# A change to a kernel

A Trainium2 kernel in Tile. Each change is traced through the code before it is run; then its result is given, and at the end why.

## The inputs

From the reference program:

~~~python
D_MODEL = 1024
BATCH = 1
SEQ = 256
DEPTH = 2
N_MEM = 256
EPS = 1e-6
A_WIDTH = D_MODEL // 2
A_CONV = 3
B_HEADS = 8
B_HEAD_DIM = D_MODEL // (2 * B_HEADS)
DILATED_PATTERN = ((128, 1), (512, 4), (2048, 16))
C_HEADS = 8
C_HEAD_DIM = D_MODEL // C_HEADS
C_CONV = 4
C_CHUNK = 64
X_HEADS = 4
X_HEAD_DIM = 64
D_FF = 2816
N_EXPERTS = 8
TOP_K = 2
D_FF_EXPERT = D_FF // 2
N_EVEN = (DEPTH + 1) // 2
N_ODD = DEPTH // 2
N_META = 16
BLOCK = 128
D_INNER = 2 * D_MODEL
SSD_HEAD_DIM = 64
SSD_HEADS = D_INNER // SSD_HEAD_DIM
SSD_GROUPS = 8
SSD_HEADS_PER_GROUP = SSD_HEADS // SSD_GROUPS
SSD_STATE = 128
CONV_WIDTH = 4
CONV_DIM = D_INNER + 2 * SSD_GROUPS * SSD_STATE
ATTN_HEAD_DIM = 64
ATTN_Q_HEADS = D_MODEL // ATTN_HEAD_DIM
ATTN_KV_HEADS = ATTN_Q_HEADS // 4
ATTN_REP = ATTN_Q_HEADS // ATTN_KV_HEADS
D_ATTN = ATTN_Q_HEADS * ATTN_HEAD_DIM
D_KV = ATTN_KV_HEADS * ATTN_HEAD_DIM
WINDOW = 128
ROPE_THETA = 10000.0
N_BRANCH = 2
D_FF_2 = 4 * D_MODEL
def setup_inputs(seed=0):
    out = dict(first_inputs(seed))
    for name, value in second_inputs(seed + 1).items():
        if name != "x":
            out[name + "_2"] = value
    return out
def setup_inputs(seed=0):
    import zlib
    import numpy as np
    out = dict(_drawn_inputs(seed))
    spreads = {}
    factors = {'norm_xattn': 8.0,
     'ev_k_norm': 2.894,
     'xa_q_norm': 2.935,
     'norm1_g_2': 3.955,
     'b_gate_2': 8.0,
     'conv_b_2': 8.0,
     'd_skip_2': 64.0,
     'ssd_norm_g_2': 5.996,
     'q_norm_g_2': 8.0,
     'k_norm_g_2': 8.0,
     'sinks_2': 26.243,
     'norm2_g_2': 2.953}
    for name, (base, spread) in spreads.items():
        noise = np.random.default_rng([zlib.crc32(name.encode()), seed]).standard_normal(out[name].shape)
        drawn = base * np.exp(spread * noise) if base else spread * noise
        out[name] = jnp.asarray(drawn.astype(out[name].dtype))
    for name, factor in factors.items():
        out[name] = (out[name] * factor).astype(out[name].dtype)
    return out
~~~

## The kernel

This version passes the check below. Parts that the changes do not touch are left out, as marked.

~~~python
import numpy as np
import concourse.bass as bass
from concourse import mybir
F32 = mybir.dt.float32
F32R = mybir.dt.float32r
AF = mybir.ActivationFunctionType
ALU = mybir.AluOpType
AX = mybir.AxisListType
P = 128
D = 1024
T1 = 256
META = 16
T2 = 272
EPS = 1e-6
BIG = 1e30
WCOLS = 2048
COMMON = {
    "acc": (T2, 1), "sq": (T2, 2), "hn": (T2, 2), "rb": (T2, 1), "hsq": (T2, 2), "cv": (T2, 2), "sth": (T2, 2),
    "W": (512, 2), "rsv": (72, 3), "rtok": (4, 2), "hst": (24, 4), "den": (16, 2), "am": (16, 6), "gain2": (1, 4),
    "xt": (2 * T2, 24),
}
RINGS_A = {
    "xe": (2 * T2, 4), "tA": (T2, 3), "tB": (T2, 3), "tC": (T2, 3), "yv": (T2, 2), "L": (T2, 12), "KV": (2 * T2, 5), "xk": (2 * T2, 2),
    "oa": (P, 2),
}
RINGS_B = {
    "yv": (T2, 2), "L": (T1, 16), "lv": (7 * P, 1), "B": (512, 12), "vp": (T1, 4), "on": (T1, 4), "vn": (T1, 4),
    "S": (P, 4), "kd": (P, 4), "oa": (P, 4), "jk": (P, 1),
# ... lines 29 to 35 stand in the diff
    "xe": (2 * T2, 8), "tA": (T2, 2), "tB": (T2, 2), "tC": (256, 1), "yv": (256, 2), "L": (T2, 15), "KV": (2 * T2, 3),
    "mask": (432, 1), "vb": (256, 1), "E": (1024, 2), "q0": (P, 2), "dt": (96, 6), "ac": (384, 1),
# ... lines 38 to 43 stand in the diff
BV = [(0, 72), (72, 72), (144, 128)]
def _tiles(w, cols, c):
# ... lines 46 to 65 left out
class Pack:
    def __init__(self):
        self.parts, self.off, self.n = [], {}, 0
    def add(self, name, a):
# ... lines 70 to 72 left out
        self.parts.append(a)
# ... lines 74 to 94 left out
    p.add("before", np.tile((e[None, :] < e[:, None]).reshape(1, 64), (P, 1)))
# ... lines 96 to 104 left out
    p.rope = np.concatenate([cos.T[i % 32], sin.T[i % 32] * sign[:, None].astype(np.float32)], axis=1)
# ... lines 106 to 108 left out
    add = np.where(ok, 0.0, -BIG).astype(np.float32)
# ... lines 110 to 194 left out
class Net:
    def __init__(self, tc, A, soff, coff, ctx, first):
        self.tc, self.nc, self.A = tc, tc.nc, A
# ... lines 198 to 207 left out
        self.uid, self.loads, self.rings = 0, 0, {}
# ... lines 209 to 214 left out
        self.first = self.load(first, 8)
# ... lines 216 to 221 left out
    def use(self, rings, pool):
        for tag, (words, bufs) in rings.items():
            self.rings[tag] = (pool, words, bufs)
# ... lines 225 to 230 left out
    def wt(self, shape, tag):
        pool, words, bufs = self.rings[tag]
        self.uid += 1
        t = pool.tile([P, words], F32, name=f"{tag}_{self.uid}", tag=tag, bufs=bufs)
        n = int(np.prod(shape[1:]))
        v = t[:shape[0], :n]
        if len(shape) == 3:
            v = v.rearrange("p (a b) -> p a b", b=shape[2])
        elif len(shape) == 4:
            v = v.rearrange("p (a b c) -> p a b c", b=shape[2], c=shape[3])
        return v
    def xt(self, tag="xt"):
        pool, words, bufs = self.rings[tag]
        self.uid += 1
        return pool.tile([P, 2, T2], F32R, name=f"{tag}_{self.uid}", tag=tag, bufs=bufs)
# ... lines 246 to 251 left out
    def load(self, ap, kt):
# ... lines 253 to 255 left out
        out = []
        step = kt if n <= WCOLS // 2 else (kt + 1) // 2
# ... lines 258 to 264 stand in the diff
            self.nc.sync.dma_start(raw, ap[:, k0 * c:k0 * c + m])
            out.append((m // c, c, raw))
        return out
    def weights(self, ap, kt):
        nc = self.nc
        out = []
        for t, c, raw in ap if isinstance(ap, list) else self.load(ap, kt):
            self.uid += 1
            hi = self.whi.tile([P, WCOLS // 2], F32R, name=f"whi_{self.uid}", tag="whi")
            lo = self.wlo.tile([P, WCOLS // 2], F32R, name=f"wlo_{self.uid}", tag="wlo")
# ... lines 275 to 278 left out
    def mm3(self, out, wh, wl, x, t0, t1, start, stop):
        mm = self.nc.tensor.matmul
# ... lines 281 to 287 stand in the diff
            wk = self.weights(ap, kt)
            cols = [(s, min(P, wk[0][0].shape[1] - s)) for s in range(0, wk[0][0].shape[1], P)]
            for group in [cols] if fresh else [[c] for c in cols]:
                ps = [self.mm()[:w, :t1 - t0] for s, w in group]
                for k, (wh, wl) in enumerate(wk):
                    for p, (s, w) in zip(ps, group):
                        self.mm3(p, wh[:, s:s + w], wl[:, s:s + w], X[k], t0, t1, k == 0, k == kt - 1)
# ... lines 295 to 300 stand in the diff
        kt = len(X)
        for j, ap in enumerate(aps):
            wk = self.weights(ap, kt)
            c = wk[0][0].shape[1]
            for b, (o, n) in enumerate(blocks):
# ... lines 306 to 311 left out
                evac(j, b, ps)
    def split(self, dst, src, scale=None):
        nc = self.nc
        if scale is None:
            nc.scalar.activation(dst[:, 0], src, AF.Copy)
            nc.vector.tensor_tensor(out=dst[:, 1], in0=src, in1=dst[:, 0], op=ALU.subtract)
        else:
            nc.scalar.activation(dst[:, 0], src, AF.Copy, scale=scale)
            nc.vector.scalar_tensor_tensor(out=dst[:, 1], in0=src, scalar=scale, in1=dst[:, 0],
                                           op0=ALU.mult, op1=ALU.subtract)
    def rsqrt(self, out, in_, scale, n, eps=EPS):
        nc = self.nc
        V = nc.vector
        t = self.wt([P, 3, n], "rsv")
        v, a, y = (t[:, i, :] for i in range(3))
        V.tensor_scalar(out=v, in0=in_, scalar1=scale, scalar2=eps, op0=ALU.mult, op1=ALU.add)
# ... lines 328 to 331 left out
        V.tensor_scalar(out=y.bitcast(I32), in0=v.bitcast(I32), scalar1=1, scalar2=None, op0=ALU.logical_shift_right)
        V.tensor_scalar(out=y.bitcast(I32), in0=y.bitcast(I32), scalar1=-1.0, scalar2=float(0x5f3759df),
# ... lines 334 to 338 left out
    def rms(self, src, gain, T, blocks, pre, both=None, rb=None):
        nc = self.nc
        X = [self.xt() for _ in range(8)]
        if pre is None:
            ss = [self.sm()[:, :1] for _ in blocks]
# ... lines 344 to 388 left out
    def head_stats(self, sqs, blocks, scale, row=None):
        nc = self.nc
        nh, nb = 2 * len(sqs), len(blocks)
        ps = self.sm()
# ... lines 393 to 401 left out
        V = nc.vector
        p3 = ps[:, :nb * nh].rearrange("p (b h) -> p b h", b=nb)
        bc = row[:, :nb].unsqueeze(2).to_broadcast((P, nb, nh))
        V.tensor_tensor(out=r3, in0=p3, in1=bc, op=ALU.mult)
        V.tensor_tensor(out=r3, in0=r3, in1=bc, op=ALU.mult)
        self.rsqrt(r, r, scale, nb * nh)
        V.tensor_tensor(out=r3, in0=r3, in1=bc, op=ALU.mult)
# ... lines 409 to 411 left out
        ps = self.sm()
# ... lines 413 to 431 left out
    def hv(self, t0=META):
        return [self.h[:, k, t0:] for k in range(8)]
    def residual(self, t0=META):
        def evac(m, ps):
# ... lines 436 to 440 left out
    def even_mixer(self):
        nc, A = self.nc, self.A
        X, rb, r = self.rms(self.hv(), self.S("norm_mix0"), T1, B1, pre=False)
# ... lines 444 to 454 left out
        self.first = None
# ... lines 456 to 461 left out
        cnt, add = (self.wt([P, 2, 256], "KV") for _ in range(2))
# ... lines 463 to 467 left out
        V = [self.wt([P, 512], "KV") for _ in range(2)]
# ... lines 469 to 471 left out
        Y = [self.xt() for _ in range(8)]
# ... lines 473 to 510 left out
        st = {}
# ... lines 512 to 532 left out
    def cross_kv(self, l):
        nc, A = self.nc, self.A
# ... lines 535 to 539 left out
        X, _, _ = self.rms(mem, self.S(f"norm_mem{l}"), T1, B1, pre=True)
# ... lines 541 to 561 left out
    def cross(self, l, kv):
        nc, A = self.nc, self.A
        k, v = kv
        X, _, r = self.rms(self.hv(), self.S(f"norm_xattn{l}"), T1, B1, pre=None)
        q = [self.xt() for _ in range(2)]
        sqs = []
        def qev(m, ps):
# ... lines 569 to 575 left out
        Y = [self.xt() for _ in range(2)]
        for b in range(2):
            for j in range(2):
                o = self.wt([P, P], "oa")
                first = None
                for u in range(2):
# ... lines 582 to 595 left out
                    first = tp if first is None else first
# ... lines 597 to 609 left out
    def swiglu(self):
        nc, A = self.nc, self.A
        X, rb, _ = self.rms(self.hv(), self.S("norm_ffn0"), T1, B1, pre=False)
        st = {}
# ... lines 614 to 635 left out
        V = nc.vector
        t = self.wt([P, 4, n], "W")
        a, s, s2, p = (t[:, i, :] for i in range(4))
        V.scalar_tensor_tensor(out=a, in0=x, scalar=-1.0, in1=x, op0=ALU.mult, op1=ALU.max)
        nc.scalar.activation(s, a, AF.Exp, scale=-1.0)
        V.tensor_scalar(out=a, in0=s, scalar1=2.0, scalar2=None, op0=ALU.add)
        V.reciprocal(a, a)
        V.tensor_tensor(out=s, in0=s, in1=a, op=ALU.mult)
        V.tensor_tensor(out=s2, in0=s, in1=s, op=ALU.mult)
        V.tensor_scalar(out=p, in0=s2, scalar1=1.0 / 17, scalar2=None, op0=ALU.mult)
        for c in (15, 13, 11, 9, 7, 5, 3):
            V.scalar_tensor_tensor(out=p, in0=p, scalar=1.0 / c, in1=s2, op0=ALU.add, op1=ALU.mult)
        V.scalar_tensor_tensor(out=p, in0=p, scalar=1.0, in1=s, op0=ALU.add, op1=ALU.mult)
        V.tensor_scalar(out=a, in0=x, scalar1=0.0, scalar2=None, op0=ALU.max)
        V.scalar_tensor_tensor(out=out, in0=p, scalar=2.0, in1=a, op0=ALU.mult, op1=ALU.add)
    def conv(self, ps, w, n, bias=None):
# ... lines 652 to 664 left out
        nc.scalar.activation(th, x, AF.Tanh, scale=0.5)
        nc.vector.scalar_tensor_tensor(out=out, in0=th, scalar=1.0, in1=x, op0=ALU.add, op1=ALU.mult)
    def delta_mixer(self):
        nc, A = self.nc, self.A
        V, G, mm = nc.vector, nc.gpsimd, nc.tensor.matmul
        rb = self.wt([P, T2], "rb")[:, :T1]
        Xu, X, r = self.rms(self.hv(), self.S("norm_mix1"), T1, B1, pre=False, both=[], rb=rb)
        gates = [None] * 8
        def gate(m, ps):
# ... lines 674 to 690 left out
        V.tensor_scalar(out=beta, in0=beta, scalar1=0.5, scalar2=0.5, op0=ALU.mult, op1=ALU.add)
        V.tensor_tensor(out=tmp, in0=tp[:, :, 8:16], in1=self.S("oddtb").unsqueeze(1).to_broadcast((P, 2, 8)), op=ALU.add)
# ... lines 693 to 695 left out
        V.scalar_tensor_tensor(out=g, in0=g, scalar=-1.0, in1=ea.unsqueeze(1).to_broadcast((P, 2, 8)),
                               op0=ALU.mult, op1=ALU.mult)
# ... lines 698 to 702 left out
        V.tensor_scalar(out=sc[:, 3, :], in0=cs[:, 0:16], scalar1=-1.0, scalar2=None, op0=ALU.mult)
        nc.scalar.activation(sc[:, 4, :], sc[:, 2, :], AF.Exp)
        V.tensor_scalar(out=sc[:, 5, :], in0=sc[:, 4, :], scalar1=-1.0, scalar2=None, op0=ALU.mult)
        V.tensor_tensor(out=dl[:, 0, :], in0=cs[:, 16:24], in1=gc[:, 0, :], op=ALU.subtract)
        nc.scalar.activation(dl[:, 0, :], dl[:, 0, :], AF.Exp)
        og = self.wt([P, 1], "dog")
        V.tensor_scalar(out=og, in0=self.S("odog"), scalar1=0.5, scalar2=None, op0=ALU.mult)
# ... lines 710 to 713 left out
        Y = [self.xt() for _ in range(8)]
        st, heads = {}, {}
        blk = lambda b: slice(b * P, b * P + P)
        def pair(i):
            T = [[st[(2 * i + u, n)] for n in range(3)] for u in range(2)]
            hs = slice(2 * i, 2 * i + 2)
            ub = lambda t: t.rearrange("p (u b) -> p u b", u=2)
            hb = lambda t: t[:, :, hs].rearrange("p b u -> p u b")
# ... lines 722 to 743 left out
            E, x = (self.wt([P, 4, P], "B") for _ in range(2))
# ... lines 745 to 797 left out
            two = [slice(2 * u, 2 * u + 2) for u in range(2)]
            return [(2 * i + u, T[u], x[:, t, :], at[:, t, :], c[:, t], vs[:, t], kds[:, u:u + 1], rq2[:, t])
                    for u, t in enumerate(two)]
        def head(h, T, X, at, c, vs, kds, rq2):
# ... lines 802 to 825 left out
            oa = self.wt([P, P], "oa")
# ... lines 827 to 845 left out
        def finish(h):
            to = self.sm()[:, :256]
            for b in range(2):
                self.transpose(to[:, blk(b)], heads[h][:, b, :])
            yv = self.wt([P, T1], "yv")
            V.scalar_tensor_tensor(out=yv, in0=to, scalar=og, in1=gates[h], op0=ALU.mult, op1=ALU.mult)
            self.split(Y[h][:, :, :T1], yv)
# ... lines 853 to 858 left out
        for i in range(4):
            self.linear([A["od_in"][j] for j in range(3 * i, 3 * i + 3)], X, 0, T1, inev, m0=6 * i)
            steps = pair(i)
# ... lines 862 to 871 left out
        for _ in range(5):
# ... lines 873 to 879 left out
        for ps in acc:
            mm(ps, zero.to_broadcast((1, P)), zero.to_broadcast((1, 512)), start=True, stop=False)
        for i in range(4):
            wk = self.weights(A["od_out"][i], 2)
            for m in range(8):
                ps = acc[m // 2][:, m % 2 * 256:m % 2 * 256 + 256]
                for u, (wh, wl) in enumerate(wk):
                    s = slice(m * P, m * P + P)
                    self.mm3(ps, wh[:, s], wl[:, s], Y[2 * i + u], 0, T1, False, i + u == 4 and m % 2 == 1)
# ... lines 889 to 891 left out
    def route(self):
        nc, A = self.nc, self.A
        V = nc.vector
        X, _, rtok = self.rms(self.hv(), self.S("norm_ffn1"), T1, B1, pre=None)
        lf = self.wt([8, T1], "ba")
        self.linear([A["router"][0]], X, 0, T1, lambda m, ps: V.tensor_copy(lf, ps))
# ... lines 898 to 900 left out
        lg = self.wt([P, 2, 8], "rt")
        V.tensor_tensor(out=lg, in0=tp.rearrange("p (b e) -> p b e", b=2),
                        in1=rtok[:, :2].unsqueeze(2).to_broadcast((P, 2, 8)), op=ALU.mult)
        U = [[self.xt("xe") for _ in range(4)] for _ in range(2)]
        for b in range(2):
            for j in range(4):
                tp = self.sm()
                for part in range(2):
                    for i in range(2):
                        self.transpose(tp[:, part * 256 + i * P:part * 256 + i * P + P],
                                       X[2 * j + i][:, part, b * P:b * P + P].bitcast(F32))
                self.copy(b + j, U[b][j][:, :, :256], tp.rearrange("p (a c) -> p a c", a=2))
        rank = self.wt([P, 2, 8], "rt")
        four = (P, 2, 8, 8)
        mine, other = lg.unsqueeze(3).to_broadcast(four), lg.unsqueeze(2).to_broadcast(four)
        before = self.C("before").rearrange("p (a b) -> p a b", a=8).unsqueeze(1).to_broadcast(four)
        gt, eq = (self.wt([P, 2, 8, 8], "rt2") for _ in range(2))
        V.tensor_tensor(out=eq, in0=other, in1=mine, op=ALU.is_equal)
        V.tensor_tensor(out=gt, in0=other, in1=mine, op=ALU.is_gt)
        V.tensor_tensor(out=eq, in0=eq, in1=before, op=ALU.mult)
        V.tensor_tensor(out=gt, in0=gt, in1=eq, op=ALU.add)
        V.tensor_reduce(out=rank, in_=gt, op=ALU.add, axis=AX.X)
        o1, o2, mk, cb, t = (self.wt([P, 2, 8], "rt") for _ in range(5))
        V.tensor_scalar(out=o1, in0=rank, scalar1=0.0, scalar2=None, op0=ALU.is_equal)
        V.tensor_scalar(out=o2, in0=rank, scalar1=1.0, scalar2=None, op0=ALU.is_equal)
        V.tensor_tensor(out=mk, in0=o1, in1=o2, op=ALU.add)
        ps = self.sm()[:, :24]
# ... lines 928 to 933 left out
        pos = self.wt([P, 2, 8], "rt")
# ... lines 935 to 941 stand in the diff
        V.tensor_reduce(out=v[:, 1, :], in_=t, op=ALU.add, axis=AX.X)
        V.tensor_tensor(out=v[:, 1, :], in0=v[:, 1, :], in1=v[:, 0, :], op=ALU.subtract)
        nc.scalar.activation(v[:, 1, :], v[:, 1, :], AF.Exp)
        V.tensor_scalar(out=v[:, 2, :], in0=v[:, 1, :], scalar1=1.0, scalar2=None, op0=ALU.add)
        V.reciprocal(v[:, 2, :], v[:, 2, :])
        V.tensor_tensor(out=v[:, 1, :], in0=v[:, 1, :], in1=v[:, 2, :], op=ALU.mult)
# ... lines 948 to 952 left out
        V.tensor_reduce(out=most, in_=ps[:, 16:24], op=ALU.max, axis=AX.X)
        self.most = self.const.tile([P, 1], mybir.dt.int32, name="most")
        V.tensor_copy(self.most, most)
        rc = self.wt([P, 2, 8, 2], "rt")
# ... lines 957 to 963 stand in the diff
            for b in range(2):
# ... lines 965 to 977 stand in the diff
            for k in range(8):
                ps = self.sm()
                for part in range(2):
                    for b in range(2):
                        mm(ps[:, part * 256:part * 256 + 256], U[b][k // 2][:, part, (k % 2) * P:(k % 2) * P + P],
                           cols[b].rearrange("p e s -> p (e s)"), start=b == 0, stop=b == 1)
                self.copy(k if pr == 0 else 0, xg[k][:, :, :256], ps.rearrange("p (a c) -> p a c", a=2))
            gT = self.wt([P, 2, T1], "KV").bitcast(F32R)
# ... lines 986 to 991 left out
            for i in range(2):
                e = 2 * pr + i
                ps = self.sm()[:, :2]
                for b in range(2):
                    mm(ps, cols[b][:, i, :].bitcast(F32), rc[:, b, e, :], start=b == 0, stop=b == 1)
# ... lines 997 to 1003 left out
                def hidden(n, gate, up):
                    t, a = self.wt([P, n], "sth"), self.wt([P, n], "cv")
# ... lines 1006 to 1018 stand in the diff
                    for k, (wh, wl) in enumerate(wk):
                        xh, xl = (xg[k][:, q, i * P:i * P + P] for q in range(2))
# ... lines 1021 to 1034 stand in the diff
                        for n in range(2):
                            s = slice(512 * n, 512 * n + 512)
# ... lines 1037 to 1039 left out
                y = [self.xt() for _ in range(4)]
                for c in range(4):
                    self.split(y[c][:, :, :256], po[c // 2][:, (c % 2) * 256:(c % 2) * 256 + 256], scale=cs)
                ys.append(y)
            for m in range(8):
                ps = self.mm()[:, :T1]
                for i in range(2):
                    for part in range(2):
# ... lines 1048 to 1053 stand in the diff
        nc.tensor.matmul(ps, self.C("swap"), t, start=True, stop=True)
        a = self.wt([P, T2], "tB")
        nc.vector.tensor_tensor(out=a, in0=ps, in1=self.ropes[:, 1, :], op=ALU.mult)
        nc.gpsimd.tensor_tensor(out=t, in0=t, in1=self.ropes[:, 0, :], op=ALU.mult)
        nc.vector.tensor_tensor(out=out, in0=t, in1=a, op=ALU.add)
    def second_start(self):
        nc, A = self.nc, self.A
        self.ropes = self.wt([P, 2, T2], "KV")
        nc.sync.dma_start(self.ropes.rearrange("p a b -> p (a b)"), A["rope"])
# ... lines 1063 to 1067 left out
        for t, s, c in ((self.identr, self.ident, 1.0), (self.upaddr, self.C("upadd"), 1.0),
                        (self.onesr, self.ones[:64, :16], 1.0), (self.hsel, self.C("hsel")[:64], 1.0),
                        (self.nsel, self.C("hsel")[:64], -1.0)):
            nc.scalar.activation(t, s, AF.Copy, scale=c)
    def attention(self, l, Xu, X, r, t0, Y):
        nc, A = self.nc, self.A
        V, mm = nc.vector, nc.tensor.matmul
        kt = self.wt([P, 2, T2], "KV")
        sqs, raw = [], []
        def kev(m, ps):
            t = self.wt([P, T2], "tA")
            nc.scalar.activation(t, ps, AF.Copy)
            raw.append(t)
            s = self.wt([P, T2], "hsq")
            nc.scalar.activation(s, ps, AF.Square)
            sqs.append(s)
        self.linear([self.first if self.first else A[f"k{l}"][0]], Xu, 0, T2, kev, fresh=True)
        self.first = None
        rk = self.head_stats(sqs, B2, 1.0 / 64, r)
        for j in range(2):
            bc = self.head_bcast(rk, j, B2)
            V.scalar_tensor_tensor(out=raw[j], in0=raw[j], scalar=self.S(f"kg{l}"), in1=bc, op0=ALU.mult, op1=ALU.mult)
            self.rope(raw[j], kt[:, j, :])
        va, vb = self.wt([72, 2, 256], "KV"), self.wt([P, 256], "vb")
        vt = [va[:, 0, :], va[:, 1, :], vb]
        vcol = [r[:72, 0:1], r[:72, 3:4], r[:, 2:3]]
        def vev(j, b, ps):
            if b:
                V.tensor_scalar(out=vt[b], in0=ps, scalar1=vcol[b], scalar2=None, op0=ALU.mult)
            else:
                nc.scalar.activation(vt[b], ps, AF.Copy, scale=vcol[b])
        self.linear_tok([A[f"v{l}"][0]], Xu, BV, vev)
        nsink = self.wt([P, 16], "ms")
        V.tensor_scalar(out=nsink, in0=self.S(f"sink{l}"), scalar1=-1.0, scalar2=None, op0=ALU.mult)
        yield
        def qev(m, ps):
            t = self.wt([P, T2], "tA")
            nc.scalar.activation(t, ps, AF.Copy, scale=self.S(f"qg{l}"))
# ... lines 1106 to 1124 stand in the diff
                n = 144 if b == 1 else T2
                msk = self.amask[:, 0:144] if b == 1 else self.amask[:, 144:144 + T2]
                q0 = B2[b][0]
                for j in range(4):
                    den, mx, es = (self.wt([P, 2], "am") for _ in range(3))
                    o = self.wt([P, P], "oa")
                    first = None
                    for u in range(2):
# ... lines 1133 to 1136 left out
                        V.tensor_tensor_reduce(out=s, in0=ps, in1=msk, scale=rqs[i // 4][:, b, i % 4:i % 4 + 1],
                                               scalar=nsink[:, 8 * jp + i:8 * jp + i + 1], op0=ALU.add, op1=ALU.min,
                                               accum_out=mx[:, u:u + 1])
                        nc.scalar.activation(s, s, AF.Exp, scale=-1.0, bias=mx[:, u:u + 1], accum_out=den[:, u:u + 1])
                        tp = self.sm()
                        first = tp if first is None else first
# ... lines 1143 to 1155 left out
                        nc.scalar.activation(es[:, u:u + 1], es[:, u:u + 1], AF.Exp)
                        V.tensor_tensor(out=den[:, u:u + 1], in0=den[:, u:u + 1], in1=es[:, u:u + 1], op=ALU.add)
# ... lines 1158 to 1183 stand in the diff
        bc = lambda t: t.unsqueeze(2).to_broadcast((META, 8, META))
        ps = [self.sm()[:META, :64] for _ in range(2)]
# ... lines 1186 to 1196 left out
        V.tensor_tensor(out=s, in0=s, in1=am, op=ALU.subtract)
        mx, den, es = (self.wt([META, 8], "ms") for _ in range(3))
        sink = self.S(f"sink{l}")[:META, 8 * jp:8 * jp + 8]
        V.tensor_reduce(out=mx, in_=s, op=ALU.min, axis=AX.X)
        V.scalar_tensor_tensor(out=mx, in0=sink, scalar=-1.0, in1=mx, op0=ALU.mult, op1=ALU.min)
        V.tensor_tensor(out=s, in0=s, in1=bc(mx), op=ALU.subtract)
        nc.scalar.activation(s, s, AF.Exp, scale=-1.0)
        V.tensor_reduce(out=den, in_=s, op=ALU.add, axis=AX.X)
        V.tensor_tensor(out=es, in0=mx, in1=sink, op=ALU.add)
        nc.scalar.activation(es, es, AF.Exp)
        V.tensor_tensor(out=den, in0=den, in1=es, op=ALU.add)
        V.reciprocal(den, den)
        V.tensor_tensor(out=s, in0=s, in1=bc(den), op=ALU.mult)
# ... lines 1210 to 1223 left out
        for j in range(4):
            self.split(Y[4 * jp + j][:, :, :META], tp[:, j * META:j * META + META])
    def ssd_start(self, l, X, t0):
        nc, A = self.nc, self.A
        V, mm = nc.vector, nc.tensor.matmul
        dtf = self.wt([32, T2], "hsq")
        self.linear([A[f"dt{l}"][0]], X, 0, T2, lambda m, ps: nc.scalar.activation(dtf, ps, AF.Copy))
        tp = self.sm()[:, :96]
        for b, (o, _) in enumerate(B2):
# ... lines 1233 to 1237 left out
        V.tensor_tensor(out=ac, in0=tp.rearrange("p (b h) -> p b h", b=3), in1=bc3(self.S(f"dtb{l}")), op=ALU.add)
        self.softplus(flat(dt), flat(ac), 96)
        nc.scalar.activation(cd[:, 0, :], self.S(f"alog{l}"), AF.Exp)
        V.scalar_tensor_tensor(out=adt, in0=dt, scalar=-1.0, in1=bc3(cd[:, 0, :]), op0=ALU.mult, op1=ALU.mult)
# ... lines 1242 to 1259 left out
        pos = self.wt([64, 384], "ac").bitcast(F32R)
# ... lines 1261 to 1279 left out
    def ssd_decay(self, g, pos):
        mm = self.nc.tensor.matmul
        E = self.wt([P, 2, 512], "E")
        for p in range(2):
# ... lines 1284 to 1288 left out
            for b in range(2):
                mm(p4[:, :, b, :], pos[:, P * b + P:P * b + 2 * P],
                   self.nsel[:, h:h + 2].unsqueeze(2).to_broadcast((64, 2, P)), start=False, stop=False)
            for i in range(2):
                mm(ps[:, 256 * i:256 * i + 256], self.hsel[:, h + i:h + i + 1].to_broadcast((64, P)), pos[:, P:],
                   start=False, stop=i == 1)
            self.nc.scalar.activation(E[:, p], ps, AF.Exp)
        return E
    def ssd_group(self, l, g, st, E, xs, B, C, sz, t0, Y):
        nc = self.nc
        V, mm = nc.vector, nc.tensor.matmul
        dt, ea, dd, cd, pos, cw, E0 = st
# ... lines 1301 to 1306 left out
        for i in range(2):
            self.transpose(tp[:M, i * P:i * P + P], xs[i][:, :M])
# ... lines 1309 to 1315 left out
        S = [self.wt([P, 256], "yv") for _ in range(2)]
        nc.scalar.activation(S[0], sp[:, :256], AF.Copy)
        if not t0:
            x0 = self.wt([P, 256], "tB")[:M]
# ... lines 1320 to 1326 left out
            y0 = self.wt([P, 256], "tC")[:M]
# ... lines 1328 to 1333 stand in the diff
            o = M + P * b
            mm(bt[:, P + P * b:2 * P + P * b], B[:, o:o + P], C[:, o:o + P], start=True, stop=True)
        B1t = self.wt([P, P], "q0")
        nc.scalar.activation(B1t, bt[:, :P], AF.Copy)
# ... lines 1338 to 1343 stand in the diff
                self.transpose(xp[:, 256 * b + P * i:256 * b + P * i + P], xs[i][:, M + P * b:M + P * b + P])
        x4 = lambda t: t.rearrange("p (b h d) -> p b h d", b=2, h=4)
        b24 = lambda t: t[:, 1:3, hs].unsqueeze(3).to_broadcast((P, 2, 4, 64))
        xd = self.wt([P, 256], "tA")
# ... lines 1348 to 1357 stand in the diff
                e = E[:, i // 2, (i % 2) * 256 + b * P:(i % 2) * 256 + b * P + P]
                c = 256 * b + 64 * i
                mm(yd[:, c:c + 64], e, xt[:, c:c + 64], start=True, stop=True)
        for b in range(2):
            mm(yo[:, 256 * b:256 * b + 256], C[:, M + P * b:M + P * b + P], S[b], start=True, stop=True)
# ... lines 1363 to 1368 stand in the diff
                self.transpose(yT[:, 256 * i + P * b:256 * i + P * b + P], yt[:, 256 * b + P * i:256 * b + P * i + P])
        for i in range(2):
            D1 = D_[:, 2 * g + i:2 * g + i + 1]
            if not t0:
                V.scalar_tensor_tensor(out=xs[i][:, :M], in0=xs[i][:, :M], scalar=D1,
                                       in1=tp[:, 416 + i * M:416 + i * M + M], op0=ALU.mult, op1=ALU.add)
            V.scalar_tensor_tensor(out=xs[i][:, M:], in0=xs[i][:, M:], scalar=D1, in1=yT[:, 256 * i:256 * i + 256],
                                   op0=ALU.mult, op1=ALU.add)
        sq = []
        for i in range(2):
            V.tensor_tensor(out=sz[i][:, t0:], in0=xs[i][:, t0:], in1=sz[i][:, t0:], op=ALU.mult)
# ... lines 1380 to 1385 stand in the diff
            mm(ss[:, b:b + 1], sq[0][:, o:o + P], self.ones[:, 0:1], start=True, stop=True)
# ... lines 1387 to 1392 stand in the diff
        for i in range(2):
            yn = self.wt([P, T2], "hn")
            V.scalar_tensor_tensor(out=yn[:, t0:], in0=sz[i][:, t0:], scalar=SG[:, 2 * g + i:2 * g + i + 1],
                                   in1=bc[:, t0:], op0=ALU.mult, op1=ALU.mult)
            self.split(Y[2 * g + i][:, :, t0:], yn[:, t0:])
    def mixers(self, l, Xu, X, r, t0):
# ... lines 1399 to 1410 stand in the diff
                t = self.wt([P, T2], "L")
                if i < 4:
                    m = (2 * g + i) if i < 2 else (16 + g if i == 2 else 24 + g)
                    c = self.conv(ps, cw[:, 4 * m:4 * m + 4], T2, bias=cw[:, 128 + m:129 + m])
                    th = self.wt([P, T2], "sth")
                    nc.scalar.activation(th, c, AF.Tanh)
                    V.scalar_tensor_tensor(out=t, in0=th, scalar=1.0, in1=c, op0=ALU.add, op1=ALU.mult)
                    (xs if i < 2 else bcs).append(t)
                else:
# ... lines 1420 to 1431 stand in the diff
        t0 = META if l == 1 else 0
        Xu, X, r = self.rms(self.hv(0), self.S(f"norm1{l}"), T2, B2, pre=False, both=[BV[1]])
        hb = self.wt([P, 16], "ms")
# ... lines 1435 to 1442 stand in the diff
            nc.scalar.activation(th[:, t0:], ps, AF.Tanh, scale=0.5, bias=self.hb[0][:, m:m + 1])
            st[m] = th
        def sev(m, ps):
            a = self.wt([P, T2], "hn")
            V.scalar_tensor_tensor(out=a[:, t0:], in0=st[m][:, t0:], scalar=1.0, in1=ps, op0=ALU.add, op1=ALU.mult)
            V.tensor_tensor(out=a[:, t0:], in0=a[:, t0:], in1=ag[m][:, t0:], op=ALU.add)
            x = self.xt()
            self.split(x[:, :, t0:], a[:, t0:], scale=0.5)
            mg.append(x)
        for c in range(4):
            self.linear([A[f"gs{l}"][c]], X, t0, T2, gev, m0=2 * c)
            self.linear([A[f"sd{l}"][2 * c + i] for i in range(2)], Ys, t0, T2, sev, m0=2 * c)
        self.linear([A[f"wo{l}"][i] for i in range(4)], mg, t0, T2, self.residual(t0))
        if l == 0 and self.stop == "h1_0" or l == 1 and self.stop == "h1_1":
            return
        T = T2 - t0
        X, rb, _ = self.rms(self.hv(t0), self.S(f"norm2{l}"), T, B1 if t0 else B2, pre=False)
# ... lines 1460 to 1462 left out
        def up(m, ps):
            a = self.wt([P, T2], "tA")[:, :T]
            nc.scalar.activation(a, ps, AF.Relu)
            b = self.wt([P, T2], "tB")[:, :T]
            V.tensor_tensor(out=b, in0=a, in1=a, op=ALU.mult)
            hid[m] = self.xt("xe" if m % 16 > 7 else "xt")
# ... lines 1469 to 1473 left out
        for half in range(2):
            self.linear([A[f"up{l}"][i] for i in range(8 * half, 8 * half + 8)], X, 0, T, up, m0=16 * half, fresh=not half)
            self.linear([A[f"down{l}"][half][m] for m in range(8)], [hid[16 * half + k] for k in range(16)], 0, T, dn)
def body(tc, A, outs, soff, coff, stop=None):
    from contextlib import ExitStack
    with ExitStack() as ctx:
        two = stop is not None and stop.startswith("h")
        n = Net(tc, A, soff, coff, ctx, A["k0" if two else "ev_qk"][0])
# ... lines 1482 to 1486 left out
        if not two:
            with tc.tile_pool(name="keep", bufs=1) as n.keep:
# ... lines 1489 to 1506 left out
                with tc.tile_pool(name="wkc", bufs=1) as wk:
                    n.use(RINGS_C, wk)
                    n.cross(1, kv1)
# ... lines 1510 to 1519 stand in the diff
        with tc.tile_pool(name="wk2", bufs=1) as wk:
# ... lines 1521 to 1528 left out
def kernel(**inputs):
    import concourse.bacc as _bacc
    import concourse.tile as _tile
    from concourse.bass_utils import run_bass_kernel_spmd as _run
# ... lines 1533 to 1542 left out
~~~

## The check

Each version is built for the chip and then run in the instruction-level simulator with its race detector on. The run must end, and the outputs must be finite and agree with the reference within bounds. A version can fail by a data race, a semaphore race, a deadlock, NaN or inf, wrong values, a read of memory that it has not written, or a refusal by the build. The simulator fills memory that was never written with NaN and refuses most reads of bytes that still belong to an earlier tile. Tile gives a tile its slot at its first write; tiles of one tag take their slots in the order in which the code first writes them, while other ready work may be reordered; a deadlock over slots is found when the kernel is built.

## Change 1, to the kernel above

~~~diff
--- before.py
+++ after.py
@@ -29,7 +29,7 @@
     "ba": (T2, 1), "dsc": (128, 1), "dea": (32, 1), "dog": (1, 1), "dz": (1, 1), "dhs": (48, 3), "dos": (2, 4), "dfo": (2, 4),
 }
 RINGS_C = {
-    "xe": (2 * T2, 8), "raw2": (WCOLS // 2, 2), "tB": (T2, 2), "tC": (T2, 2), "act": (512, 9), "KV": (2 * T2, 6), "oa": (P, 2),
+    "xe": (2 * T2, 8), "raw2": (WCOLS // 2, 3), "tB": (T2, 2), "tC": (T2, 2), "act": (512, 7), "KV": (2 * T2, 6), "oa": (P, 2),
     "ba": (T2, 1), "rt": (32, 10), "rt2": (128, 2), "slot": (2, 16),
 }
 RINGS2 = {
@@ -38,6 +38,8 @@
     "cw": (176, 1), "e0": (512, 1), "fr": (336, 1), "gp": (4, 4), "oa": (P, 2), "at": (T2, 2), "mt": (128, 1),
     "ms": (16, 6), "W2": (512, 2),
 }
+MOE_LATE = 20
+DOWN_LATE = 2
 C_SCALE = 128 ** -0.5
 B1 = [(0, 128), (128, 128)]
 B2 = [(0, 16), (16, 128), (144, 128)]
@@ -258,7 +260,7 @@
         for k0 in range(0, kt, step):
             m = min(kt - k0, step) * c
             self.loads += 1
-            if "raw2" in self.rings and self.loads % 3 == 0:
+            if "raw2" in self.rings and self.loads % 2 == 0:
                 raw = self.wt([P, m], "raw2")
             else:
                 raw = self.wraw.tile([P, WCOLS // 2], F32, name=f"raw_{self.uid}_{k0}", tag="raw")[:, :m]
@@ -281,7 +283,13 @@
         mm(out, wh, x[:, 0, t0:t1], start=start, stop=False)
         mm(out, wh, x[:, 1, t0:t1], start=False, stop=False)
         mm(out, wl, x[:, 0, t0:t1], start=False, stop=stop)
-    def linear(self, aps, X, t0, t1, evac, m0=0, fresh=False):
+    def linear(self, *a, **k):
+        for _ in self.steps(*a, **k):
+            pass
+    def finish(self, steps):
+        for _ in steps:
+            pass
+    def steps(self, aps, X, t0, t1, evac, m0=0, fresh=False):
         kt = len(X)
         m = m0
         for ap in aps:
@@ -295,6 +303,7 @@
                 for p in ps:
                     evac(m, p)
                     m += 1
+                    yield
             fresh = False
     def linear_tok(self, aps, X, blocks, evac):
         mm = self.nc.tensor.matmul
@@ -935,7 +944,6 @@
         V.scalar_tensor_tensor(out=pos, in0=ps[:, 0:16].rearrange("p (b e) -> p b e", b=2), scalar=1.0, in1=mk,
                                op0=ALU.add, op1=ALU.mult)
         V.tensor_scalar(out=pos, in0=pos, scalar1=-1.0, scalar2=None, op0=ALU.add)
-        G = self.places(pos)
         v = self.wt([P, 3, 2], "rt")
         V.tensor_reduce(out=v[:, 0, :], in_=lg, op=ALU.max, axis=AX.X)
         V.tensor_tensor(out=t, in0=o2, in1=lg, op=ALU.mult)
@@ -957,7 +965,7 @@
         for b in range(2):
             V.tensor_copy(rc[:, b, :, 0], rtok[:, b:b + 1].to_broadcast((P, 8)))
         V.tensor_copy(rc[:, :, :, 1], cb)
-        return U, pos, rc, G
+        return U, pos, rc
     def places(self, pos):
         G = [[self.wt([P, 4, P], "KV").bitcast(F32R) for _ in range(2)] for _ in range(2)]
         for e in range(8):
@@ -965,13 +973,12 @@
                 self.nc.vector.tensor_scalar(out=G[b][e // 4][:, e % 4, :], in0=self.C("iota"),
                                              scalar1=pos[:, b, e:e + 1], scalar2=None, op0=ALU.is_equal)
         return G
-    def moe_round(self, U, pos, rc, G, first):
+    def moe_round(self, U, pos, rc, first):
         nc, A = self.nc, self.A
         V, mm = nc.vector, nc.tensor.matmul
         if first:
-            p2 = self.wt([P, 2, 8], "rt")
-            V.tensor_scalar(out=p2, in0=pos, scalar1=-float(first), scalar2=None, op0=ALU.add)
-            G = self.places(p2)
+            V.tensor_scalar(out=pos, in0=pos, scalar1=-float(first), scalar2=None, op0=ALU.add)
+        G = self.places(pos)
         for pr in range(4):
             xg = [self.xt() for _ in range(8)]
             cols = [G[b][pr // 2][:, 2 * (pr % 2):2 * (pr % 2) + 2, :] for b in range(2)]
@@ -1006,13 +1013,14 @@
                     nc.scalar.activation(t, gate, AF.Tanh, scale=s2[:, 0:1])
                     V.scalar_tensor_tensor(out=t, in0=t, scalar=1.0, in1=gate, op0=ALU.add, op1=ALU.mult)
                     V.scalar_tensor_tensor(out=a, in0=up, scalar=s2[:, 1:2], in1=t, op0=ALU.mult, op1=ALU.mult)
+                    yield
                     tp = self.sm()[:, :n]
                     for o in range(0, n, P):
                         self.transpose(tp[:, o:o + P], a[:, o:o + P])
                     at = self.wt([P, 2, n], "act").bitcast(F32R)
                     self.split(at, tp)
                     act.extend(at[:, :, o:o + P] for o in range(0, n, P))
-                gate = None
+                gate, late = None, iter(())
                 for j in range(11):
                     wk = self.weights(A["moe_gu"][e, j], 8)
                     ps = self.mm()[:, :256]
@@ -1021,14 +1029,18 @@
                         mm(ps, xh, wh, start=k == 0, stop=False)
                         mm(ps, xl, wh, start=False, stop=False)
                         mm(ps, xh, wl, start=False, stop=k == 7)
-                    if j == 10:
-                        hidden(P, ps[:, :P], ps[:, P:])
-                    elif j % 2:
-                        hidden(256, gate, ps)
+                    if j == 10 or j % 2:
+                        self.finish(late)
+                        late = hidden(P, ps[:, :P], ps[:, P:]) if j == 10 else hidden(256, gate, ps)
+                        next(late)
                     else:
+                        if j >= MOE_LATE:
+                            self.finish(late)
                         gate = ps
                 po = [self.mm() for _ in range(2)]
                 for c in range(6):
+                    if c == DOWN_LATE:
+                        self.finish(late)
                     wk = self.weights(A["moe_down"][e, c] if c < 5 else A["moe_last"][e, 0], 2 if c < 5 else 1)
                     for d, (wh, wl) in enumerate(wk):
                         f = 2 * c + d
@@ -1048,6 +1060,8 @@
                         mm(ps, ys[i][m // 2][:, part, (m % 2) * P:(m % 2) * P + P], gT[:, i, :],
                            start=i + part == 0, stop=i + part == 2)
                 self.residual()(m, ps)
+        if first:
+            V.tensor_scalar(out=pos, in0=pos, scalar1=float(first), scalar2=None, op0=ALU.add)
     def rope(self, t, out):
         nc = self.nc
         ps = self.sm()[:, :T2]
@@ -1106,19 +1120,19 @@
             s = self.wt([P, T2], "hsq")
             nc.scalar.activation(s, ps, AF.Square)
             sqs.append(s)
-            o = self.wt([P, T2], "L")
-            self.rope(t, o)
-            qall.append(o)
+            if m == 0:
+                two = self.xt("xe").bitcast(F32)
+                qall.extend(two[:, u, :] for u in range(2))
+            self.rope(t, qall[len(qall) - 2 + m])
         def queries(i):
             sqs.clear()
-            self.linear([A[f"q{l}"][i]], X if i > 1 else Xu, 0, T2, qev)
+            yield from self.steps([A[f"q{l}"][i]], X if i > 1 else Xu, 0, T2, qev)
             rq = self.head_stats(sqs, B2, 1.0 / 64, None if i > 1 else r)
             V.tensor_scalar(out=rq, in0=rq, scalar1=-0.125, scalar2=None, op0=ALU.mult)
             rqall.append(rq)
         qall, rqall = [], []
         for i in range(2):
-            queries(i)
-        yield
+            yield from queries(i)
         for jp in range(2):
             qt, rqs = qall[4 * jp:4 * jp + 4], rqall[2 * jp:2 * jp + 2]
             for b in (1, 2):
@@ -1158,26 +1172,21 @@
                         V.reciprocal(den[:, u:u + 1], den[:, u:u + 1])
                         V.tensor_scalar(out=o[:, lo:lo + 64], in0=tp[:, 384:448], scalar1=den[:, u:u + 1],
                                         scalar2=None, op0=ALU.mult)
+                        if u == 0:
+                            yield
                     self.transpose(first[:, :P], o)
                     self.split(Y[4 * jp + j][:, :, q0:q0 + P], first[:, :P])
+                    yield
                     if not jp and (b, j) in ((1, 2), (2, 1)):
-                        queries(2 + (b == 2))
-                    yield
+                        yield from queries(2 + (b == 2))
             if not t0:
                 self.meta_queries(l, jp, qt, kt, rqs, va, Y)
-    def attention_out(self, l, X, Y, t0):
-        nc, A = self.nc, self.A
-        V = nc.vector
-        ag = []
-        def gev(m, ps):
-            ag.append(self.wt([P, T2], "L"))
-            nc.scalar.activation(ag[m][:, t0:], ps, AF.Tanh, scale=0.5, bias=self.hb[1][:, m:m + 1])
+    def attention_out(self, l, Y, ag, t0):
+        A, V = self.A, self.nc.vector
         def aev(m, ps):
             a = ag[m][:, t0:]
             V.scalar_tensor_tensor(out=a, in0=a, scalar=1.0, in1=ps, op0=ALU.add, op1=ALU.mult)
-        self.linear([A[f"ga{l}"][c] for c in range(4)], X, t0, T2, gev)
         self.linear([A[f"ad{l}"][c] for c in range(4)], Y, t0, T2, aev)
-        return ag
     def meta_queries(self, l, jp, qt, kt, rqs, va, Y):
         nc = self.nc
         V, mm = nc.vector, nc.tensor.matmul
@@ -1328,6 +1337,7 @@
             V.tensor_copy(y0, sp[:M, 256:])
             for i in range(2):
                 self.transpose(tp[:, 416 + i * M:416 + i * M + M], y0[:, i * P:i * P + P])
+        yield
         bt = self.sm()[:, :384]
         self.transpose(bt[:, :P], B[:, M:M + P])
         for b in range(2):
@@ -1338,6 +1348,7 @@
         for p in range(2):
             e = E[:, p].rearrange("p (i t) -> p i t", i=2)
             V.tensor_tensor(out=e, in0=e, in1=bt[:, P:].unsqueeze(1).to_broadcast((P, 2, 256)), op=ALU.mult)
+        yield
         xp = self.sm()
         for b in range(2):
             for i in range(2):
@@ -1348,10 +1359,12 @@
         V.tensor_tensor(out=h4(xd), in0=h4(xp[:, :256]), in1=b4(dd[:, 1, hs], P, 64), op=ALU.mult)
         xt = self.wt([P, 512], "W2")
         V.tensor_tensor(out=x4(xt), in0=x4(xp), in1=b24(dt), op=ALU.mult)
+        yield
         sp = self.sm()[:, :256]
         mm(sp, B1t, xd, start=True, stop=True)
         V.tensor_tensor(out=h4(S[1]), in0=h4(S[0]), in1=b4(cd[:, 1, hs], P, 64), op=ALU.mult)
         V.tensor_tensor(out=S[1], in0=S[1], in1=sp, op=ALU.add)
+        yield
         yd, yo = self.sm(), self.sm()
         for b in range(2):
             for i in range(4):
@@ -1363,6 +1376,7 @@
         yt = self.wt([P, 512], "W2")
         V.tensor_tensor(out=x4(yt), in0=x4(yo), in1=b24(ea), op=ALU.mult)
         V.tensor_tensor(out=yt, in0=yt, in1=yd, op=ALU.add)
+        yield
         yT = self.sm()
         for i in range(2):
             for b in range(2):
@@ -1380,6 +1394,7 @@
             sq.append(self.wt([P, T2], "sq"))
             nc.scalar.activation(sq[i][:, t0:], sz[i][:, t0:], AF.Square, scale=0.5)
         V.tensor_tensor(out=sq[0][:, t0:], in0=sq[0][:, t0:], in1=sq[1][:, t0:], op=ALU.add)
+        yield
         ss = self.sm()
         blocks = list(enumerate(B2))[1 if t0 else 0:]
         for b, (o, n) in blocks:
@@ -1387,6 +1402,7 @@
         r = self.wt([P, 4], "gp")
         b0 = blocks[0][0]
         self.rsqrt(r[:, b0:3], ss[:, b0:3], 1.0 / 256, 3 - b0)
+        yield
         bc = self.sm()[:, :T2]
         for b, (o, n) in blocks:
             mm(bc[:, o:o + n], r[:n, b:b + 1].to_broadcast((n, P)), self.ident[:n, :n], start=True, stop=True)
@@ -1399,12 +1415,14 @@
         nc, A = self.nc, self.A
         V = nc.vector
         Ya = [self.xt() for _ in range(8)]
-        Ys = [self.xt("xe") for _ in range(8)] + [self.xt() for _ in range(8)]
         att = self.attention(l, Xu, X, r, t0, Ya)
         next(att)
         st = self.ssd_start(l, X, t0)
         cw = st[5]
-        next(att)
+        for _ in range(4):
+            next(att)
+        Ys = []
+        chain = iter(())
         for g in range(8):
             xs, bcs, sz = [], [], []
             def ev(i, ps):
@@ -1420,12 +1438,27 @@
                     self.silu2(t[:, t0:], ps)
                     sz.append(t)
             E = self.ssd_decay(g, st[4])
-            self.linear([A[f"ssd{l}"][3 * g + c] for c in range(2)], X, 0, T2, ev)
-            self.linear([A[f"ssd{l}"][3 * g + 2]], X, t0, T2, ev, m0=4)
-            self.ssd_group(l, g, st, E, xs, bcs[0], bcs[1], sz, t0, Ys)
-            for _ in range(3):
+            for part in (self.steps([A[f"ssd{l}"][3 * g + c] for c in range(2)], X, 0, T2, ev),
+                         self.steps([A[f"ssd{l}"][3 * g + 2]], X, t0, T2, ev, m0=4)):
+                for _ in part:
+                    next(chain, None)
+                    next(att, None)
+            for _ in chain:
                 next(att, None)
-        return Ya, Ys
+            Ys += [self.xt("xe" if g < 2 or g > 5 else "xt") for _ in range(2)]
+            chain = self.ssd_group(l, g, st, E, xs, bcs[0], bcs[1], sz, t0, Ys)
+        ag = []
+        def gev(m, ps):
+            ag.append(self.wt([P, T2], "L"))
+            nc.scalar.activation(ag[m][:, t0:], ps, AF.Tanh, scale=0.5, bias=self.hb[1][:, m:m + 1])
+        for _ in self.steps([A[f"ga{l}"][c] for c in range(4)], X, t0, T2, gev):
+            next(chain, None)
+            next(att, None)
+        for _ in chain:
+            pass
+        for _ in att:
+            pass
+        return Ya, Ys, ag
     def second_layer(self, l):
         nc, A = self.nc, self.A
         V = nc.vector
@@ -1435,8 +1468,8 @@
         V.tensor_scalar(out=hb[:, :8], in0=self.S(f"bgs{l}"), scalar1=0.5, scalar2=None, op0=ALU.mult)
         V.tensor_scalar(out=hb[:, 8:], in0=self.S(f"bga{l}"), scalar1=0.5, scalar2=None, op0=ALU.mult)
         self.hb = (hb[:, :8], hb[:, 8:])
-        Ya, Ys = self.mixers(l, Xu, X, r, t0)
-        ag = self.attention_out(l, X, Ya, t0)
+        Ya, Ys, ag = self.mixers(l, Xu, X, r, t0)
+        self.attention_out(l, Ya, ag, t0)
         st, mg = {}, []
         def gev(m, ps):
             th = self.wt([P, T2], "sth")
@@ -1510,10 +1543,10 @@
                     if done("xa1"):
                         return
                     r = n.route()
-                    n.moe_round(*r, 0)
                     most = tc.nc.values_load(n.most[0:1, 0:1], min_val=0, max_val=256)
                     with tc.If(most > P):
                         n.moe_round(*r, P)
+                    n.moe_round(*r, 0)
                     n.rings.pop("raw2")
                     if done("ffn1"):
                         return
~~~

### Trace

1. The diff, hunk by hunk.
- `RINGS_C`: `raw2` goes from 2 to 3 slots, `act` from 9 to 7.
- New constants `MOE_LATE = 20` and `DOWN_LATE = 2`.
- `load` takes `raw2` on every second load.
- `linear` now drains the generator `steps`, which yields after each evacuation; `finish` drains a generator.
- `route` no longer builds `G`; `moe_round` builds it and shifts `pos` in place.
- `hidden` becomes a generator, split after `a` is written.
- `pos` is shifted back when `first` is nonzero.
- Queries go to `xe` tiles instead of `L`, and yield.
- The attention loop yields after `u == 0` and after each split.
- `attention_out` loses `gev`; `mixers` gains it.
- `ssd_group` gets seven yields. `mixers` runs group g-1's chain inside group g, and `Ys` is split between `xe` and `xt`.
- `body` runs the conditional round before round 0.

2. Space. One `raw2` slot is 1024 words, +4096 B per partition. Two `act` slots are 2 × 512 words, -4096 B. The sum is unchanged. `RINGS2` has no altered count.

3. The generator names. Does `finish` or `steps` collide with the local `finish(h)` or `steps = pair(i)` in `delta_mixer`? Those are locals, and the methods are reached through `self`. Every caller that wants no interleaving uses `linear`, which exhausts the generator. Closed.

4. Attention yields. The first `next(att)` stops after `nsink`. Four more run q0 m0, q0 m1, q1 m0 and q1 m1. The statistics of q1 are left to the sixth `next`. Could a later `sqs.clear()` drop them? `yield from queries(i)` continues through `head_stats` before `jp = 0` starts, so `rqall[0:2]` is complete at its slice. `dtf` uses `hsq` in `ssd_start`, before any query square, and queries 0 and 1 then fill the two slots in turn. Closed.

5. Query storage. At m=0 `qall.extend` adds two views and `qall[len(qall) - 2 + m]` is the first; at m=1 it is the second. After query 1 the list has four views, after query 3 eight, so `qall[4:8]` is right. `rope` writes all T2 columns of each view before a score reads them. The view is F32, the dtype that the `L` tile had.

6. Counting trips for `xe`, eight slots. After the five initial steps, jp=0 has 8 blocks × 2 yields + 4 query yields = 20, and jp=1 has 16: 36 yields, so the 37th `next` ends it. Group 0 gives 6 nexts. A later group gives 6 while its linears run, where six of the chain's seven yields are used, and one more in `for _ in chain`: 7. Totals are 6, 13, 20, 27, 34, 41, so attention ends in the third step of group 5.
First writes of `xe`: q0, q1, then q2 (7th next, group 1), Ys 0 and 1 (end of group 1), q3 (15th next, group 2), Ys 2 and 3 (end of group 2): eight tiles. Ys 12 and 13 (group 6) are written at the end of group 7, and Ys 14 and 15 in the `ga` loop. Does any later code read q0 or q1 by then? Attention, both `meta_queries` calls included, has ended in group 5. The slots are free in program order.

7. `xt`, 24 slots. At the peak, X holds 8, Ya 8, and Ys of groups 2 to 5 hold 8: exactly 24. Is `Xu` still live as another set? Its last readers are queries 0 and 1, both issued before the group loop; Ys 4 is written in group 3. The later `mg` tiles follow `attention_out`, the last reader of Ya. No cycle over slots appears.

8. Chain against the next group. `L` has 15 slots; two groups hold 12. In the `ga` loop group 7 holds 6 and `ag` up to 8, total 14. `E` has 2: group g+1's is made while group g's waits, and g+2's follows the end of chain g. `yv`: two S tiles per chain, one chain at a time. `W2`: `xt` then `yt`, two. `tA`: `xd` spans one yield, in which at most one `qev` tile is created and consumed. `hn`, `sq` and `gp` serve one chain at a time. The `ga` loop has 4 × 2 = 8 steps, enough for the chain's seven yields plus its end. Closed.

9. PSUM across yields. Tiles carried are `tp` of the chain when l=0 (its columns from 416 are read near the end) and `first` of attention. At the worst chain step `yd` and `yo` join them: four banks. At the attention step for u=1, `ps` and a new `tp` join: four. The counts behind `sm()` and `mm()` stand in omitted lines; nothing printed contradicts four. `yd` and `yo` are consumed by `yt` in the same segment, with no dependence on attention. Can one stream's `start=True` clear bits of another's open sum? The Trainium skill's PSUM page says that a first matmul clears its whole bank over the quadrants written, but these streams hold separate `sm` or `mm` tiles, and no accumulation is left open over a yield. Closed.

10. Weights over yields. A 256-column, 8-k matrix makes two raw pieces, two `whi` and two `wlo`. SSD and a query can each keep one matrix across a yield: four `whi` tiles. The pool count is omitted. The remaining matmuls of the SSD matrix do not read the query's weights; whether a shorter pool would only delay the query or close a cycle is left open.

11. MoE. For j=1, 3, 5, 7, 9 each `hidden` runs to its yield; the second half runs at the following odd j or at j=10. After j=10 `act` holds f=0..9. Down trips c=0 and c=1 read f=0..3; `finish(late)` at c=2 adds f=10, read at c=5. `act` needs six tiles per expert out of seven. `cv` and `sth` hold one late pair, finished before the next begins. `gate` and `up` are consumed before the yield.

12. Round order. Inside the `If`, `pos` becomes pos-128, then gets +128. Positions are small integers or -1, so fp32 restores them exactly. `G` of each round takes four of six `KV` slots, and `gT` the rest in turn. `rt` holds lg, rank, five, pos, v and rc: ten. Both rounds only add to `h`, and `U`, `rc` and `pos` were made before. Does round 0 see a half-shifted `pos` if the branch is not taken? Both shifts are inside the branch, so it sees the original. The sums differ only by rounding order.

13. Weighing. No certain fault emerged. The riskiest new access is the reuse of the query `xe` slots by Ys 12 to 15; it closes because `next(att, None)` has exhausted attention in group 5. The remaining doubt is the omitted pool counts for `sm` and the weights, where a shortage would show as a slot deadlock at build. The forecast is that the version passes.

Verdict before the run: it passes the check (chance of passing: 80 in 100).

### Result

The version passed the check.

## Why change 1 passed

A near version deadlocked:

~~~text
DeadlockException: Deadlock detected!
Tile KV_1374_8330 (needed by I-8327, BassTileConditionalBlock from kernel.py::1547) is waiting for a slot of tag 'KV' of pool 'wkc' (bufs=6); only 4 of that tag's slots are held (by KV_1366_8272, KV_1367_8273, KV_1368_8274, KV_1369_8275), but this control-flow block can't start until as many are free as its body uses.
If the tiles on a line above must be live at the same time, raise bufs= for their tag or give some of them another tag.
  line 1571, in kernel: with _tile.TileContext(nc) as tc:
~~~

From that version to this one:

~~~diff
--- before.py
+++ after.py
@@ -945,5 +945,4 @@
                                op0=ALU.add, op1=ALU.mult)
         V.tensor_scalar(out=pos, in0=pos, scalar1=-1.0, scalar2=None, op0=ALU.add)
-        G = self.places(pos)
         v = self.wt([P, 3, 2], "rt")
         V.tensor_reduce(out=v[:, 0, :], in_=lg, op=ALU.max, axis=AX.X)
@@ -967,5 +966,5 @@
             V.tensor_copy(rc[:, b, :, 0], rtok[:, b:b + 1].to_broadcast((P, 8)))
         V.tensor_copy(rc[:, :, :, 1], cb)
-        return U, pos, rc, G
+        return U, pos, rc
     def places(self, pos):
         G = [[self.wt([P, 4, P], "KV").bitcast(F32R) for _ in range(2)] for _ in range(2)]
@@ -975,11 +974,10 @@
                                              scalar1=pos[:, b, e:e + 1], scalar2=None, op0=ALU.is_equal)
         return G
-    def moe_round(self, U, pos, rc, G, first):
+    def moe_round(self, U, pos, rc, first):
         nc, A = self.nc, self.A
         V, mm = nc.vector, nc.tensor.matmul
         if first:
-            p2 = self.wt([P, 2, 8], "rt")
-            V.tensor_scalar(out=p2, in0=pos, scalar1=-float(first), scalar2=None, op0=ALU.add)
-            G = self.places(p2)
+            V.tensor_scalar(out=pos, in0=pos, scalar1=-float(first), scalar2=None, op0=ALU.add)
+        G = self.places(pos)
         for pr in range(4):
             xg = [self.xt() for _ in range(8)]
@@ -1063,4 +1061,6 @@
                            start=i + part == 0, stop=i + part == 2)
                 self.residual()(m, ps)
+        if first:
+            V.tensor_scalar(out=pos, in0=pos, scalar1=float(first), scalar2=None, op0=ALU.add)
     def rope(self, t, out):
         nc = self.nc
~~~

The easiest place to break is the new order in `body`: the block under `with tc.If(most > P):` is now written before `n.moe_round(*r, 0)`. `RINGS_C` gives `KV` 6 slots. In the near version `route` ran `G = self.places(pos)`, four `KV` tiles, and returned them in `r`. Round 0, after the block, reads them, so they stay live across it.

The conditional body takes `KV` tiles too: `G = self.places(p2)` needs four, and each of the four `gT` tiles one. The message states the deciding rule: the block "can't start until as many are free as its body uses". With KV_1366_8272 to KV_1369_8275 held, two were free, fewer than the four for `places` alone. The block waited for tiles whose release, by the written order, needs round 0, and round 0 comes after the block.

This version drops that call and `G` from the return, and writes `G = self.places(pos)` inside `moe_round`. No `G` then lives across the block, and each round's four can be released before the next round needs them. What crosses is `U` in `xe` and `pos` and `rc` in `rt`; no printed line of the body takes a tile of either tag.

The kernel before the change also built `G` in `route`, but called `n.moe_round(*r, 0)` first, so its readers preceded the block.

On a chip. No chip run of this version is shown, and a pass in the simulator leaves that open.

The trace in hindsight. The forecast was right. Step 12 came nearest: it saw that each round builds its own `G` and that `pos` and `rc` are made beforehand. It did not ask whether the block can start while tiles are held across it, which is the point the near run exposes; step 13 named the `xe` reuse instead. Recounted: 36 attention yields, the 37th `next` in the third step of group 5, 24 `xt` tiles, 14 of 15 `L` slots, 6 of 7 `act` tiles, ten `rt` tiles. Steps 9 and 10 rest on left-out pool counts, as they say; the pass settles that the build found no slot deadlock there. The `slot` ring of `RINGS_C`, whose uses stand in left-out lines, was not examined in the trace.

To carry over. When a change moves a conditional block ahead of other work, count per tag the tiles made before the block and read after it, and, for a tag that has such tiles, check that the remaining slots cover what the block's body takes.
